# A change to a kernel

A Trainium2 kernel in raw Bass. Each change is traced through the code before it is run; then its result is given, and at the end why.

## The inputs

From the reference program:

~~~python
D_MODEL = 1024
BATCH = 1
SEQ = 512
DEPTH = 2
ATT_HEADS = 8
ATT_HEAD_DIM = 64
ATT_WIDTH = ATT_HEADS * ATT_HEAD_DIM
DILATED_PATTERNS = ((128, 1), (512, 4), (2048, 16))
ATT_BLOCK = 128
ROPE_THETA = 500000.0
ROPE_DIM = ATT_HEAD_DIM // 4
MLSTM_HEADS = 4
MLSTM_HEAD_DIM = 128
MLSTM_WIDTH = MLSTM_HEADS * MLSTM_HEAD_DIM
MLSTM_CHUNK = 64
CONV_WIDTH = 4
FORGET_BIAS = 3.0
D_FF = 4 * D_MODEL
NORM_EPS = 1e-6
COL_AQ = 0
COL_AK = COL_AQ + ATT_WIDTH
COL_AV = COL_AK + ATT_WIDTH
COL_MQ = COL_AV + ATT_WIDTH
COL_MK = COL_MQ + MLSTM_WIDTH
COL_MV = COL_MK + MLSTM_WIDTH
COL_MO = COL_MV + MLSTM_WIDTH
COL_MI = COL_MO + MLSTM_WIDTH
COL_MF = COL_MI + MLSTM_HEADS
COL_GA = COL_MF + MLSTM_HEADS
COL_GB = COL_GA + D_MODEL
D_IN = COL_GB + D_MODEL
GRID_W = 64
CTX_LEN = 256
N_MIXERS = 4
Q_BLOCK = 128
ROPE_BASE = 10000.0
EPS = 1e-6
F32 = jnp.float32
MLA_HEADS = 16
MLA_Q_RANK = 384
MLA_KV_RANK = 256
MLA_NOPE = 64
MLA_ROPE = 32
MLA_V = 64
MLA_WIDTH = MLA_HEADS * MLA_V
def setup_inputs(seed=0):
    out = dict(first_inputs(seed))
    for name, value in second_inputs(seed + 1).items():
        if name != "x":
            out[name + "_2"] = value
    return out
def setup_inputs(seed=0):
    import zlib
    import numpy as np
    out = dict(_drawn_inputs(seed))
    spreads = {}
    factors = {'conv_b': 5.617,
     'mlstm_norm_w': 2.667,
     'ada_b_2': 2.739,
     'mla_q_norm_2': 8.0,
     'mla_w_uq_2': 3.212,
     'mla_kv_norm_2': 8.0,
     'gla_b_gf_2': 6.236,
     'gla_b_gb_2': 7.545,
     'gla_o_norm_2': 5.84}
    for name, (base, spread) in spreads.items():
        noise = np.random.default_rng([zlib.crc32(name.encode()), seed]).standard_normal(out[name].shape)
        drawn = base * np.exp(spread * noise) if base else spread * noise
        out[name] = __import__('jax').numpy.asarray(drawn.astype(out[name].dtype))
    for name, factor in factors.items():
        out[name] = (out[name] * factor).astype(out[name].dtype)
    return out
~~~

## The kernel

This version passes the check below. Parts that the changes do not touch are left out, as marked.

~~~python
from contextlib import ExitStack
import numpy as np
import concourse.bass as bass
from concourse import mybir
P = 128
F32 = mybir.dt.float32
F32R = mybir.dt.float32r
I32 = mybir.dt.int32
ALU = mybir.AluOpType
ACT = mybir.ActivationFunctionType
AX_X = mybir.AxisListType.X
SEQ, CTX, DM = 512, 256, 1024
XT, CT, KT = SEQ // P, CTX // P, DM // P
T = XT + CT
DEPTH = 2
# ... lines 16 to 33 left out
C_ID, C_ATT, C_TRI, C_UP, C_ONES, C_NSEL, C_SEL2, C_AX, C_INV, C_LOW, C_END = (
# ... lines 35 to 37 left out
B_GATE, NORM_G, Q_NORM, KV_NORM, COND, O_NORM, COLS_END = 136, 168, 184, 187, 189, 205, 207
def constants():
# ... lines 40 to 46 left out
    c[:, C_UP:C_UP + P] = p[:, None] <= p[None, :]
    c[:, C_LOW:C_LOW + P] = p[:, None] >= p[None, :]
    c[:, C_ONES:C_ONES + P] = 1.0
# ... lines 50 to 56 stand in the diff
        at = C_AX + t * 64
        for half, pos in enumerate((tok // 64, tok % 64)):
            ang = (pos[t * P:(t + 1) * P, None].astype(np.float32) * inv).astype(np.float32)
            co, si = np.cos(ang), np.sin(ang)
            c[:, at + half * 16:at + half * 16 + 16] = np.concatenate([co, co], 1)
            c[:, at + 32 + half * 16:at + 48 + half * 16] = np.concatenate([-si, si], 1)
    c[:, C_INV:C_INV + 8] = (np.float32(ROPE_THETA) ** (-np.arange(0, 16, 2, dtype=np.float32) / 16))
    return c
LAST = "the last one so far"
class Signal:
    def __init__(self, sem, step=1):
        self.sem, self.step, self.count, self.value = sem, step, 0, {}
    def of(self, key=None):
        self.count += self.step
        self.value[key] = self.count
        return self.sem, self.step
    def also(self, key):
        self.value[key] = self.count
    def count_again(self):
        self.count = 0
    def when(self, key):
        return self.sem, self.count if key is LAST else self.value.get(key)
# ... lines 79 to 82 left out
    def of(self, key):
        i = self.n % len(self.sems)
        self.n += 1
        self.counts[i] += 16
        self.value[key] = (self.sems[i], self.counts[i])
        return self.sems[i], 16
# ... lines 89 to 101 left out
    def then_inc(self, sem, by):
        return self
    def wait_ge(self, sem, value):
        return self
# ... lines 106 to 113 left out
    def wait_ge(self, signal, key):
        sem, value = signal.when(key)
        if self.counting:
            return
        assert value is not None, key
        if value > self.past.get(sem.name, 0):
            self.e.wait_ge(sem, value)
            self.past[sem.name] = value
# ... lines 122 to 129 left out
        self.hi, self.lo = hi, lo
def woven(*streams):
    live = list(streams)
    while live:
        for entry in list(live):
            for _ in range(entry[1]):
                if next(entry[0], live) is live:
                    live.remove(entry)
                    break
                yield
def run(*streams):
    for _ in woven(*streams):
        pass
class Signals:
    def __init__(self, nc, ctx):
# ... lines 145 to 148 left out
        def done(name):
            return kept(Signal(ctx.enter_context(nc.semaphore(name))))
        def landed(name, n):
            return kept(Landings([ctx.enter_context(nc.semaphore(f"{name}{i}")) for i in range(n)]))
        self.setup_load = landed("setup_load", 6)
        self.rows_load = landed("rows_load", 3)
# ... lines 155 to 160 stand in the diff
        self.context_load = landed("context_load", 1)
        self.row_load = landed("row_load", 2)
        self.gate_w_load = landed("gate_w_load", 2)
        self.out_store = landed("out_store", 4)
# ... lines 165 to 168 left out
        self.w_lo = done("w_lo")
        self.product = done("product")
# ... lines 171 to 174 left out
        self.square = done("square")
# ... lines 176 to 179 left out
        self.normed = done("normed")
# ... lines 181 to 185 left out
        self.qk_turned = done("qk_turned")
# ... lines 187 to 209 left out
        self.if_turned = done("if_turned")
        self.gate_pe = done("gate_pe")
        self.gate_dve = done("gate_dve")
        self.gate_act = done("gate_act")
        self.mod_product = done("mod_product")
# ... lines 215 to 222 stand in the diff
        self.decay_sum = done("decay_sum")
        self.decay = done("decay")
# ... lines 225 to 237 left out
        self.added = done("added")
        self.relu = done("relu")
        self.hidden_hi = done("hidden_hi")
        self.hidden_lo = done("hidden_lo")
# ... lines 242 to 289 left out
class Layout:
    def place(self, name, shape, dt=F32):
        self.at = (self.at + 31) // 32 * 32
        t = self.nc.alloc_sbuf_tensor_at(name, list(shape), dt, offset=self.at)
        self.at += int(np.prod(shape[1:])) * 4
        assert self.at <= 229344, (name, self.at)
        return t
    def split(self, name, shape):
        return Split(self.place(name + "_hi", shape, F32R), self.place(name + "_lo", shape, F32R))
    def view(self, name, shape, offset, dt=F32):
        return self.nc.alloc_sbuf_tensor_at(name, list(shape), dt, offset=offset)
    def __init__(self, nc):
        self.nc, self.at = nc, 16512
        place, split = self.place, self.split
        self.cst_at = self.at
        self.cst = place("constant_columns", [P, C_END])
        self.cols = place("feature_columns", [P, 256])
# ... lines 307 to 321 left out
    def kept_tiles(self):
        place = self.place
        self.end = self.at = 229344 - 2048
# ... lines 325 to 332 stand in the diff
        self.pos_f = place("positions_f", [P, XT])
        self.at = self.base + 2 * DM * 4
        self.slab += [place(f"row_slab{i}", [P, P]) for i in (1, 2)]
    def layer_tiles(self):
        place, split = self.place, self.split
        self.at = self.base
# ... lines 339 to 353 left out
        self.tok = [place(f"token_tile{i}", [P, 512]) for i in range(2)]
# ... lines 355 to 362 left out
        self.at = att_at
# ... lines 364 to 369 left out
        self.at = qk_end
        self.gbt = place("gate_b", [P, 8, SEQ])
        self.at = self.base
        self.mixed = split("mixed", [P, 8, SEQ])
        assert self.at <= qk_end
        self.out_junk = self.view("out_junk", [P, DM], pm_at)
        self.at = self.base
        self.up = [split(f"hidden{i}", [P, 8, SEQ]) for i in range(2)]
# ... lines 378 to 384 stand in the diff
        self.norm_row = place("between_gain_row", [P, DM])
        self.ctx_res = place("context_residual", [P, CT, DM])
        self.between_junk = self.view("between_junk", [P, DM], self.base)
    def mla_tiles(self):
        place, split = self.place, self.split
        self.at = self.base
        self.hc = split("hc", [P, KT, CTX])
# ... lines 392 to 401 left out
        self.at = body
# ... lines 403 to 406 left out
        self.at = lat_at
        self.cq = split("cq", [P, 3, 768])
        self.ckv = split("ckv", [P, 2, 768])
        self.at = self.hx_at
        self.mla_qT, self.mla_kT = (split(f"mla_{n}", [NOPE + LROPE, 4, 768]) for n in ("qT", "kT"))
        assert self.at <= self.after_hc
        self.at = body
# ... lines 414 to 420 left out
        self.at = self.hx_at
        self.mla_oT = split("mla_oT", [P, KT, 768])
        assert self.at <= self.after_hc
        self.at = out_at
# ... lines 425 to 429 left out
        place, split = self.place, self.split
        self.at = self.after_hc
# ... lines 432 to 438 left out
        self.at = kept
        self.gk = place("gla_k", [P, GH, 768])
        self.cum = [place("gla_decay_fwd", [P, GH, T, GC + 1]), place("gla_decay_bwd", [P, GH, T, GC + 1])]
        end = self.at
        self.at = self.after_hc
        self.lin = place("gla_gate_lin", [P, 2, GH, 768])
        self.at = end
# ... lines 446 to 449 left out
        self.at = self.base
        self.g_gate = place("gla_gate", [P, XT, DM])
        assert self.at <= self.after_hc
        self.at = end
# ... lines 454 to 456 left out
        self.at = self.end
# ... lines 458 to 460 left out
        self.at = self.hx_at
# ... lines 462 to 470 left out
        self.at = end
# ... lines 472 to 476 left out
class Kernel(Layout):
    def __init__(self, nc, ins, out, ctx):
        super().__init__(nc)
        self.ins, self.out = ins, out
        self.S = Signals(nc, ctx)
        self.ps = ctx.enter_context(nc.psum_tensor("ps", [P, 8, 512], F32))
        self.gate_rows = nc.dram_tensor("mod_gate_rows", (DEPTH, 2, DM), F32, kind="Internal").ap()
        self.plan = sum((self.layer_plan(l) for l in range(DEPTH)), []) + self.second_plan()
# ... lines 485 to 487 left out
    def units(self, name, a, c0, n=512, k0=0, kn=8, per=4):
        v = a.rearrange("(k p) n -> p k n", p=P)
        if kn <= per:
            return [(name, v[:, k0:k0 + kn, c0:c0 + n], kn, n)]
        return [(f"{name}.{i}", v[:, k0 + i * per:k0 + (i + 1) * per, c0:c0 + n], per, n) for i in range(kn // per)]
    def layer_plan(self, l):
        w = {n: self.ins[n][l] for n in ("w_in", "w_proj_att", "w_proj_mlstm", "w_out", "w_ff1", "w_ff2")}
        units, plan = self.units, []
# ... lines 496 to 503 stand in the diff
        for g in range(2):
            plan += units(f"gb{g}.{l}", w["w_in"], COL_GB + 512 * g)
        for g in range(2):
            plan += units(f"pm{g}.{l}", w["w_proj_mlstm"], 512 * g, kn=4)
        for g in range(2):
            plan += units(f"wo{g}.{l}", w["w_out"], 512 * g)
# ... lines 510 to 515 left out
    def second_plan(self):
        ins, plan = self.ins, []
# ... lines 518 to 535 left out
    def halves(self, name):
        return [(f"{name}.{i}", 4 * i) for i in range(2)]
    def weights(self, name):
        i = self.unit_at[name]
        _, _, k, n = self.plan[i]
        w = self.w[i % 2]
        return i, k, *(part[:, 0:k * n].rearrange("p (k n) -> p k n", k=k) for part in (w.hi, w.lo))
    def staged(self, i):
        _, _, k, n = self.plan[i]
        return self.stage[i % 2][:, 0:k * n].rearrange("p (k n) -> p k n", k=k)
    def sp_weights(self, q):
        for i, (_, src, _, _) in enumerate(self.plan):
# ... lines 548 to 550 left out
    def act_split(self, q):
        S, i = self.S, self.hi_made
        if i == len(self.plan):
            return
        _, _, hi, _ = self.weights(self.plan[i][0])
        q.wait_ge(S.w_load, i)
        if i >= 2:
            q.wait_ge(S.product, ("unit", i - 2))
        q.e.activation(hi, self.staged(i), ACT.Copy).then_inc(*S.w_hi.of(i))
        self.hi_made += 1
    def dve_split(self, q):
        S, i = self.S, self.lo_made
        if i == len(self.plan):
            return
        _, _, hi, lo = self.weights(self.plan[i][0])
        q.wait_ge(S.w_hi, i)
        q.e.tensor_tensor(lo, self.staged(i), hi.bitcast(F32), ALU.subtract).then_inc(*S.w_lo.of(i))
        self.lo_made += 1
# ... lines 569 to 580 left out
    def pe_bank(self, q, b):
        for signal, key in self.full.get(b, ()):
            q.wait_ge(signal, key)
# ... lines 584 to 588 left out
    def pe_tokens(self, q, key, names, srcs, n, banks, emptied, need=None):
        S = self.S
        for u, (name, k0) in enumerate(names):
            i, kn, hi, lo = self.weights(name)
            end = u == len(names) - 1
            for j, (src, t) in enumerate(srcs):
                out = self.ps[:, banks[j], 0:n]
                q.wait_ge(S.w_lo, i)
                if u == 0:
                    self.pe_bank(q, banks[j])
                if need:
                    need(k0 + kn - 1, j)
                tok = slice(t * P, (t + 1) * P)
                for k in range(kn):
                    last = self.mm3(q.e, out, (src.hi[:, k0 + k, tok], src.lo[:, k0 + k, tok]), (hi[:, k, :], lo[:, k, :]),
                                    u == 0 and k == 0, end and k == kn - 1)
                if end or j == len(srcs) - 1:
                    last.then_inc(*S.product.of((key, j, end)))
                if j == len(srcs) - 1:
                    S.product.also(("unit", i))
                if end:
                    self.full[banks[j]] = emptied(j)
                yield end, j
    def pe_features(self, q, key, names, srcs, banks, emptied, need=None, m_tiles=4, feat=P):
        S, width = self.S, len(srcs)
        for u, (name, k0) in enumerate(names):
            i, kn, hi, lo = self.weights(name)
# ... lines 616 to 639 left out
    def dve_norm_scale(self, q, st, n, width, diag, squares, at=0):
        S, r = self.S, self.tiny[:, at:at + n]
# ... lines 642 to 651 left out
    def act_norm_scale(self, q, st, n, at=0):
        S, r = self.S, self.tiny[:, at:at + n]
# ... lines 654 to 659 left out
        S, n = self.S, 0
# ... lines 661 to 673 left out
    def act_norm(self, q, st, dst, n, kt, gain, banks, at=0):
        S, i = self.S, 0
# ... lines 676 to 685 left out
    def dve_norm(self, q, st, dst, n, width, diag, gain, banks, squares, at=0):
        S, i = self.S, 0
# ... lines 688 to 701 left out
    def act_modulated_norm(self, q, i, tmps):
        S, st, pieces = self.S, ("mod", i), self.modulated()
        gain, shift = self.mod_gain[i], self.mod_shift[i]
# ... lines 705 to 709 left out
        for n, (k, lo, m, dst, c) in enumerate(pieces):
# ... lines 711 to 719 left out
    def dve_modulated_norm(self, q, i, tmps, diag, squares):
        S, st, pieces = self.S, ("mod", i), self.modulated()
        gain, shift = self.mod_gain[i], self.mod_shift[i]
# ... lines 723 to 729 left out
        for n, (k, lo, m, dst, c) in enumerate(pieces):
# ... lines 731 to 756 left out
        S = self.S
# ... lines 758 to 762 left out
        S = self.S
# ... lines 764 to 773 left out
        S, (at, n) = self.S, self.SLAB_AT[s]
# ... lines 775 to 778 left out
        self.full[7] = [(S.columns, s)]
    def dve_columns(self, q, s):
        S, (at, n) = self.S, self.SLAB_AT[s]
# ... lines 782 to 784 left out
        S, work, pos_f = self.S, self.rope_work, self.pos_f
# ... lines 786 to 824 left out
        S, work = self.S, self.rope_work
# ... lines 826 to 828 left out
    MAIN, SIDE = (0, 1, 2, 3), (4, 5, 6, 7)
# ... lines 830 to 834 left out
        S, st = self.S, ("mix", l)
# ... lines 836 to 845 left out
        S, st = self.S, ("mix", l)
# ... lines 847 to 864 left out
        S = self.S
# ... lines 866 to 877 left out
        S = self.S
# ... lines 879 to 895 left out
        S, srcs, late = self.S, [(self.hx, t) for t in range(XT)], None
# ... lines 897 to 904 left out
        S, b, z = self.S, self.SIDE[t], self.tok[t % 2]
# ... lines 906 to 910 left out
        self.full[b] = [(S.qk_copied, (l, name, t))]
    def act_qkv(self, q, l):
        S, late = self.S, None
# ... lines 914 to 923 left out
        S, wide = self.S, lambda ap, n: ap.unsqueeze(1).broadcast_to([P, AH, n])
# ... lines 925 to 963 left out
        S, (i, h) = self.S, self.ATT[u]
# ... lines 965 to 969 left out
        self.full[b] = [(S.att_min, (l, u))]
    def pe_att_turn(self, q, l, u):
        S, (i, h) = self.S, self.ATT[u]
# ... lines 973 to 977 left out
        self.full[6] = [(S.att_copied_dve if h % 2 else S.att_copied_act, (l, u))]
    def pe_att_values(self, q, l, u):
        S, (i, h) = self.S, self.ATT[u]
# ... lines 981 to 987 left out
        self.full[7] = [(S.att_y, (l, u))]
# ... lines 989 to 1007 left out
        S, (i, h) = self.S, self.ATT[u]
# ... lines 1009 to 1016 left out
        S, (i, h) = self.S, self.ATT[u]
# ... lines 1018 to 1023 left out
    def dve_att_values(self, q, l, u):
        S, (i, h) = self.S, self.ATT[u]
# ... lines 1026 to 1033 left out
        if h == AH - 1:
            tok = slice(i * P, (i + 1) * P)
# ... lines 1036 to 1050 left out
        S, (i, h) = self.S, self.ATT[u]
# ... lines 1052 to 1055 left out
        S, (i, h) = self.S, self.ATT[u]
# ... lines 1057 to 1062 left out
    def act_att_values(self, q, l, u):
        S, (i, h) = self.S, self.ATT[u]
        if h == AH - 1:
            tok = slice(i * P, (i + 1) * P)
# ... lines 1067 to 1069 left out
        S, toks, X = self.S, [(self.hx, SEQ)], [(self.hx, t) for t in range(XT)]
# ... lines 1071 to 1074 left out
        for _ in self.pe_tokens(q, ("mv", l), self.halves(f"mv.{l}"), X, 512, self.MAIN, lambda t: [(S.mv, (l, t))]):
            yield
        for _ in self.pe_tokens(q, ("mo", l), self.halves(f"mo.{l}"), X, 512, self.MAIN, lambda t: [(S.mo, (l, t))]):
            yield
        for _ in self.pe_features(q, ("mif", l), [(f"mif.{l}", 0)], toks, self.MAIN, lambda m: [(S.if_raw, l)], None, 1, 2 * MH):
# ... lines 1080 to 1086 left out
        self.full[1] = [(S.gate_dve, (l, "if"))]
        yield
    def act_mlstm_inputs(self, q, l):
        S = self.S
# ... lines 1091 to 1098 left out
        for _ in self.act_units(q, [f"mif.{l}"], 1):
# ... lines 1100 to 1105 left out
        S, n = self.S, 4 * g + m
# ... lines 1107 to 1117 left out
        S = self.S
# ... lines 1119 to 1131 left out
        S, s, acc = self.S, self.conv_in[n % 2], self.mqk[:, n, :]
# ... lines 1133 to 1139 left out
    def dve_mlstm_inputs(self, q, l):
        S, late = self.S, None
# ... lines 1142 to 1147 left out
        for end, t in self.dve_units(q, self.halves(f"mv.{l}"), XT):
# ... lines 1149 to 1158 left out
        for end, t in self.dve_units(q, self.halves(f"mo.{l}"), XT):
# ... lines 1160 to 1164 left out
        for _ in self.dve_units(q, [f"mif.{l}"], 1):
# ... lines 1166 to 1168 left out
        q.wait_ge(S.if_turned, l)
        q.e.tensor_tensor(self.gates[:, 0:2, :].rearrange("p g (t h) -> p t g h", t=XT),
                          self.ps[:, 1, 0:2 * MH * XT].rearrange("p (t g h) -> p t g h", t=XT, g=2), bias, ALU.add).then_inc(*S.gate_dve.of((l, "if")))
        yield
    def act_mqk_silu(self, q, l):
        S = self.S
# ... lines 1175 to 1264 stand in the diff
        q.e.activation(G(2), G(1), ACT.Abs).then_inc(*S.act.of())
        q.wait_ge(S.act, LAST)
        q.e.activation(G(2), G(2), ACT.Exp, scale=-1.0).then_inc(*S.act.of())
        q.wait_ge(S.act, LAST)
        q.e.activation(G(2), G(2), ACT.Ln, bias=1.0).then_inc(*S.gate_act.of((l, "log")))
        yield
        yield
        yield
        q.wait_ge(S.gate_dve, (l, "floor"))
        q.e.activation(G(7), G(7), ACT.Exp, scale=-1.0).then_inc(*S.gate_act.of((l, "floor")))
        yield
    def dve_mlstm_gates(self, q, l):
        S, gates, G = self.S, self.gates, lambda j: self.gates[:, j, :]
        q.wait_ge(S.gate_act, (l, "log"))
        q.e.scalar_tensor_tensor(G(3), G(1), 0.0, G(2), ALU.min, ALU.subtract)
        q.e.memset(gates[:, 4, 0:4], 0.0).then_inc(*S.dve.of())
        for t in range(1, XT):
            q.wait_ge(S.dve, LAST)
            q.e.tensor_tensor(gates[:, 4, 4 * t:4 * t + 4], gates[:, 4, 4 * t - 4:4 * t], gates[:, 3, 4 * t - 4:4 * t], ALU.add).then_inc(*S.dve.of())
        S.dve.also((l, "before"))
        yield
        q.wait_ge(S.gate_pe, (l, "sums"))
        q.e.tensor_copy(G(5), self.ps[:, 2, 0:16]).then_inc(*S.gate_dve.of((l, "sums")))
        q.wait_ge(S.gate_dve, (l, "sums"))
        q.e.tensor_tensor(G(6), G(0), G(5), ALU.subtract).then_inc(*S.gate_dve.of((l, "rest")))
        yield
        q.wait_ge(S.gate_pe, (l, "rows"))
        q.wait_ge(S.zeroed, l)
        q.e.tensor_tensor_scan(self.mrow[:, :], self.ps[0:MH, 3, :], self.zrow[:, :], 0.0, ALU.max, ALU.max).then_inc(*S.gate_dve.of((l, "row")))
        yield
        q.wait_ge(S.gate_pe, (l, "back"))
        q.e.tensor_tensor(G(7), self.ps[:, 2, 0:16], G(5), ALU.add).then_inc(*S.gate_dve.of((l, "floor")))
        yield
    def pe_mlstm_gates(self, q, l):
        S, gates, G = self.S, self.gates, lambda j: self.gates[:, j, :]
        q.wait_ge(S.dve, (l, "before"))
        q.wait_ge(S.setup_load, "constants")
        self.pe_bank(q, 2)
        q.e.matmul(self.ps[:, 2, 0:16], self.cst[:, C_UP:C_UP + P], G(3), start=True, stop=False)
        q.e.matmul(self.ps[:, 2, 0:16], self.cst[:, C_ONES:C_ONES + P], G(4), start=False, stop=True).then_inc(*S.gate_pe.of((l, "sums")))
        self.full[2] = [(S.gate_dve, (l, "sums"))]
        yield
        q.wait_ge(S.gate_dve, (l, "rest"))
        self.pe_bank(q, 3)
        for t in range(XT):
            last = q.e.transpose(self.ps[0:MH, 3, t * P:(t + 1) * P], gates[:, 6, 4 * t:4 * t + 4], self.ident)
        last.then_inc(*S.gate_pe.of((l, "rows")))
        self.full[3] = [(S.gate_dve, (l, "row"))]
        yield
        q.wait_ge(S.gate_dve, (l, "row"))
        self.pe_bank(q, 2)
        for t in range(XT):
            last = q.e.transpose(self.ps[:, 2, 4 * t:4 * t + 4], self.mrow[:, t * P:(t + 1) * P], self.ident[0:MH, 0:MH])
        last.then_inc(*S.gate_pe.of((l, "back")))
        self.full[2] = [(S.gate_dve, (l, "floor"))]
        yield
# ... lines 1321 to 1341 stand in the diff
        for t in range(XT):
            q.e.tensor_tensor(self.mo[:, t, :], self.mo[:, t, :], self.nrow[:, 0:512], ALU.mult).then_inc(*S.gated_gain.of((l, t)))
    def pe_mlstm(self, q, l):
        S = self.S
        for h in range(MH):
            q.wait_ge(S.gate_dve, (l, "row"))
            self.pe_bank(q, 4)
# ... lines 1349 to 1382 left out
    def act_mlstm(self, q, l):
        S, rs = self.S, self.tiny[:, 100:100 + XT * MH]
# ... lines 1385 to 1400 left out
        for t in range(XT):
            yield
            q.wait_ge(S.ym_turned, (l, t))
            q.e.activation(self.y_m.hi[:, 0:4, t * P:(t + 1) * P], self.ps[:, 4 + t, :].rearrange("p (g t) -> p g t", g=4),
# ... lines 1405 to 1412 stand in the diff
            for j in range(XT):
                w, size = self.E[n % 2], (XT - j) * P
# ... lines 1415 to 1421 left out
                q.e.tensor_tensor(w[:, 0:P], w[:, 0:P], self.cst[:, C_TRI:C_TRI + P], ALU.add).then_inc(*S.decay_sum.of((l, h, j)))
# ... lines 1423 to 1430 left out
            for half in range(2):
                o2 = self.ps[:, 6 + half, 0:258].rearrange("p (i d) -> p i d", i=2)
                floor = self.gates[:, 7, :].rearrange("p (t h) -> p t h", h=MH)[:, 2 * half:2 * half + 2, h]
                q.wait_ge(S.mlstm_values, (l, h, half))
                q.e.tensor_scalar(den, o2[:, :, MHD], -1.0, None, ALU.mult).then_inc(*S.dve.of())
                q.wait_ge(S.dve, LAST)
                q.e.tensor_tensor(den, o2[:, :, MHD], den, ALU.max).then_inc(*S.dve.of())
                q.wait_ge(S.gate_act, (l, "floor"))
                q.wait_ge(S.dve, LAST)
# ... lines 1440 to 1458 left out
        for t in range(XT):
# ... lines 1460 to 1465 left out
            tok = slice(t * P, (t + 1) * P)
# ... lines 1467 to 1474 left out
        S, X = self.S, [(self.hx, SEQ)]
# ... lines 1476 to 1482 left out
        S = self.S
# ... lines 1484 to 1495 left out
        S = self.S
# ... lines 1497 to 1519 left out
        S = self.S
# ... lines 1521 to 1527 left out
        S, st = self.S, ("mlp", l)
# ... lines 1529 to 1542 left out
        S = self.S
# ... lines 1544 to 1547 left out
    def dve_mixing(self, q, l):
        S = self.S
        for g in range(2):
            for end, m in self.dve_units(q, [f"pm{g}.{l}"], 4):
# ... lines 1552 to 1560 left out
                q.e.tensor_tensor(self.mixed.lo[:, k, :], part, self.mixed.hi[:, k, :].bitcast(F32), ALU.subtract).then_inc(*S.mixed_lo.of((l, k)))
        for g in range(2):
            for end, t in self.dve_units(q, self.halves(f"wo{g}.{l}"), XT):
                if end:
                    part = self.x[:, t, g * 512:(g + 1) * 512]
                    q.wait_ge(*self.made(("wo", l, g), t))
                    q.e.tensor_tensor(part, self.ps[:, 4 * g + t, :], part, ALU.add).then_inc(*S.added.of((l, "wo", g, t)))
    def after_mlp(self, l):
        return ("mix", l + 1) if l + 1 < DEPTH else "between"
    def pe_mlp(self, q, l):
        S = self.S
        run((self.pe_norm(q, ("mlp", l), self.x_tiles(), KT, self.mlp_diag, range(8)), 1))
        for c in range(5):
            for g in range(2 * (c < 4)):
# ... lines 1575 to 1587 stand in the diff
                    if end:
                        n = 8 * c + 4 * g + m
                        r = self.relu[n % 2]
                        if n >= 2:
                            q.wait_ge(S.hidden_lo, (l, n - 2))
# ... lines 1593 to 1595 left out
                        if c >= 2:
                            q.wait_ge(S.product, ("unit", self.unit_at[f"f2.{l}.{c - 2}.1.1"]))
                        q.e.activation(self.up[c % 2].hi[:, 4 * g + m, :], r[:, :], ACT.Square).then_inc(*S.hidden_hi.of((l, n)))
            for g in range(2 * (c > 0)):
# ... lines 1600 to 1605 stand in the diff
        run((self.dve_norm(q, st, self.hx, XT, DM, self.mlp_diag, gain, range(8), lambda: q.wait_ge(S.square, (st, XT - 1))), 1))
        for c in range(5):
            for g in range(2 * (c < 4)):
                for end, m in self.dve_units(q, self.halves(f"f1.{l}.{c}.{g}"), 4):
                    if end:
# ... lines 1611 to 1615 left out
                        q.wait_ge(S.dve, LAST)
                        q.e.tensor_tensor(U.lo[:, 4 * g + m, :], s[:, :], U.hi[:, 4 * g + m, :].bitcast(F32),
                                          ALU.subtract).then_inc(*S.hidden_lo.of((l, n)))
            for g in range(2 * (c > 0)):
                for end, t in self.dve_units(q, self.halves(f"f2.{l}.{c - 1}.{g}"), XT):
                    if end:
# ... lines 1622 to 1627 stand in the diff
        q.e.dma_start(self.ctx_res[:, :, :], self.ins["ctx_2"][0].rearrange("(t p) d -> p t d", p=P)).then_inc(*S.context_load.of(0))
        q.e.dma_start(self.norm_row[:, :], self.ins["final_norm_w"].partition_broadcast(P)).then_inc(*S.row_load.of("between"))
    def act_between(self, q):
        S, st = self.S, ("mod", 0)
        for t in range(CT):
            q.wait_ge(S.context_load, 0)
            q.wait_ge(S.product, ("unit", self.unit_at["f2.1.3.1.1"]))
# ... lines 1635 to 1639 left out
        for t in range(XT):
            q.wait_ge(S.added, ("between", t))
            q.wait_ge(S.square, (st, t - 1 if t else XT + CT - 1))
            q.e.activation(self.between_junk[:, :], self.x[:, t, :], ACT.Square, accum_out=self.tiny[:, t:t + 1]).then_inc(*S.square.of((st, t)))
    def dve_between(self, q):
        S = self.S
        self.dve_norm_scale(q, "between", XT, DM, None, lambda: q.wait_ge(S.square, ("between", XT - 1)))
        q.wait_ge(S.dve, LAST)
        q.wait_ge(S.row_load, "between")
        for t in range(XT):
            q.e.scalar_tensor_tensor(self.x[:, t, :], self.x[:, t, :], self.tiny[:, t:t + 1], self.norm_row[:, :], ALU.mult,
                                     ALU.mult).then_inc(*S.added.of(("between", t)))
# ... lines 1652 to 1676 left out
        S = self.S
        for name, lo, w in self.LATENTS:
# ... lines 1679 to 1681 left out
        S = self.S
        for name, lo, w in self.LATENTS:
# ... lines 1684 to 1689 left out
        for name, lo, w in self.LATENTS:
# ... lines 1691 to 1694 left out
        S = self.S
        for name, lo, hi in (("cq", 0, QR), ("ckv", QR, QR + KVR)):
# ... lines 1697 to 1703 left out
        S = self.S
        for name, lo, hi, at, dst, gain in self.latent_pieces():
# ... lines 1706 to 1754 left out
    def dve_axial(self, q, src, dst, t, heads, done, key):
# ... lines 1756 to 1761 left out
        for f in range(2):
            for half in range(2):
                a, b = f * 16 + 8 * half, f * 16 + 8 * (1 - half)
                last = q.e.tensor_tensor(tmp[:, :, a:a + 8], src[:, :, b:b + 8], si[:, f, half, :].unsqueeze(1).broadcast_to([P, heads, 8]), ALU.mult)
# ... lines 1766 to 1839 left out
    def turned_tile(self, name, t):
        dst, tok = self.mla_qT if name == "uq" else self.mla_kT, slice(t * P, (t + 1) * P)
# ... lines 1842 to 2056 left out
    def pe_gla_gates(self, q):
        S, both = self.S, [(self.hx, SEQ), (self.hc, CTX)]
# ... lines 2059 to 2146 left out
    def pe_keys_queries(self, q):
        S, both = self.S, [(self.hx, SEQ), (self.hc, CTX)]
# ... lines 2149 to 2281 left out
    CHUNKS = [(0, ch, ch == XT - 1) for ch in range(XT)] + [(1, ch, ch == 0) for ch in reversed(range(XT))]
# ... lines 2283 to 2315 left out
    def kd_free(self, q, h, n):
# ... lines 2317 to 2321 left out
        d, ch, _ = self.CHUNKS[m if m < XT - 1 else m + 1]
        q.wait_ge(self.S.state_product, (h, d, ch))
    def before_chunk(self, n):
        d, ch, _ = self.CHUNKS[n]
# ... lines 2326 to 2458 left out
    def act_gla_output(self, q):
# ... lines 2460 to 2464 left out
        for t in range(XT):
            if t + 1 < XT:
                self.act_gate_silu(q, t + 1)
            for odd in range(2):
                gain = self.cols[:, O_NORM + odd:O_NORM + odd + 1]
# ... lines 2470 to 2498 left out
    def dve_gla_output(self, q):
# ... lines 2500 to 2507 left out
        for t in range(XT):
# ... lines 2509 to 2514 left out
            for odd in range(2):
                gain = self.cols[:, O_NORM + odd:O_NORM + odd + 1]
                tok = slice(t * P, (t + 1) * P)
# ... lines 2518 to 2525 left out
    def dve_output_product(self, q, g):
        S = self.S
        for end, t in self.dve_units(q, self.halves(f"gla_o{g}"), XT):
            if end:
# ... lines 2530 to 2535 left out
                q.e.tensor_tensor(self.x[:, t, sl], self.x[:, t, sl], z[:, :], ALU.add).then_inc(*S.added.of(("gla", g, t)))
# ... lines 2537 to 2539 left out
    def dve_final(self, q, t):
# ... lines 2541 to 2546 left out
        q.wait_ge(S.dve, LAST)
        q.e.scalar_tensor_tensor(self.x[:, t, :], self.x[:, t, :], r, self.final_row[:, :], ALU.mult, ALU.mult).then_inc(*S.added.of(("final", t)))
    def sp_store(self, q):
        S = self.S
        for t in range(XT):
            q.wait_ge(S.added, ("final", t))
# ... lines 2553 to 2559 left out
    def pool_program(self, q):
        self.pool_setup(q)
        for l in range(DEPTH):
            self.pool_layer_start(q, l)
# ... lines 2564 to 2572 stand in the diff
        self.pool_scan(q)
        self.pool_gla_output(q)
    def pe_program(self, q):
        self.full = {}
        self.pe_columns(q, 0)
        for l in range(DEPTH):
# ... lines 2579 to 2661 left out
def build(nc, ins, out):
    with ExitStack() as ctx:
# ... lines 2664 to 2669 left out
        def _(e):
            k.sp_program(Queue(e, False))
        @block.gpsimd
        def _(e):
            k.pool_program(Queue(e, False))
        @block.scalar
        def _(e):
            k.act_program(Queue(e, False))
        @block.vector
        def _(e):
            k.dve_program(Queue(e, False))
        @block.tensor
        def _(e):
# ... lines 2683 to 2688 left out
def kernel(**inputs):
# ... lines 2690 to 2694 left out
    arrays, ins = {}, {}
# ... lines 2696 to 2698 left out
    for name, a in arrays.items():
        ins[name[3:]] = nc.dram_tensor(name, a.shape, _mybir.dt.from_np(a.dtype), kind="ExternalInput").ap()
# ... lines 2701 to 2704 left out
~~~

## The check

Each version is built for the chip and then run in the instruction-level simulator with its race detector on. The run must end, and the outputs must be finite and agree with the reference within bounds. A version can fail by a data race, a semaphore race, a deadlock, NaN or inf, wrong values, a read of memory that it has not written, or a refusal by the build. The simulator fills memory that was never written with NaN and refuses most reads of bytes that still belong to an earlier tile.

## Change 1, to the kernel above

~~~diff
--- before.py
+++ after.py
@@ -50,7 +50,7 @@
     for h in range(MH):
         c[h, C_NSEL + h * P:C_NSEL + (h + 1) * P] = -1.0
     for r in range(2):
-        c[[r, 2 + r, 4], C_SEL2 + r] = 1.0
+        c[[r, 32 + r, 64 + r, 96 + r, 2], C_SEL2 + r] = 1.0
     inv = (10000.0 ** (-np.arange(8, dtype=np.float32) / 8)).astype(np.float32)
     tok = np.arange(SEQ)
     for t in range(XT):
@@ -155,6 +155,7 @@
         self.position_load = landed("position_load", 1)
         self.w_load = landed("w_load", 4)
         self.bias_load = landed("bias_load", 2)
+        self.ada_load = landed("ada_load", 1)
         self.ada_row_load = landed("ada_row_load", 2)
         self.gate_store = landed("gate_store", 2)
         self.norm_row_load = landed("norm_row_load", 2)
@@ -215,8 +216,8 @@
         self.mod_copied = done("mod_copied")
         self.mod_turned = done("mod_turned")
         self.mod_columns = done("mod_columns")
-        self.cond_hi = done("cond_hi")
-        self.cond_lo = done("cond_lo")
+        self.cond = done("cond")
+        self.cond_zeroed = done("cond_zeroed")
         self.out_gate = done("out_gate")
         self.gated_gain = done("gated_gain")
         self.max_spread = done("max_spread")
@@ -325,8 +326,6 @@
         self.slab = [place("row_slab0", [P, P])]
         self.mod_gain = [place(f"mod_gain{i}", [P, 2, 8]) for i in range(DEPTH)]
         self.mod_shift = [place(f"mod_shift{i}", [P, 2, 8]) for i in range(DEPTH)]
-        self.cond = place("silu_cond", [P, KT, 2])
-        self.cond_split = place("silu_cond_split", [P, KT, 4], F32R)
         self.mod_cols = place("mod_cols", [P, 2, 16])
         self.rope_work = place("rope_work", [P, 6, XT, 8])
         self.pos_i = place("positions", [P, XT], I32)
@@ -378,7 +377,11 @@
         self.relu = [place(f"relu{i}", [P, SEQ]) for i in range(2)]
         self.sq = [place(f"relu_sq{i}", [P, SEQ]) for i in range(2)]
         self.mlp_junk = place("mlp_junk", [P, DM])
+        diag_at = (self.at + 31) // 32 * 32
         self.mlp_diag = place("mlp_diag", [P, XT, P])
+        self.cond = self.view("silu_cond", [P, KT, 32], diag_at)
+        self.ada_row = [self.view(f"ada_row{i}", [P, 512], diag_at - 4096 + 2048 * i) for i in range(2)]
+        self.ada_stage = place("ada_stage", [P, 4, 512])
         mlp_end = self.at
         self.at = self.top = self.end - (CT + 1) * DM * 4
         assert mlp_end <= self.top
@@ -496,8 +499,6 @@
         for n, c0 in (("aq", COL_AQ), ("ak", COL_AK), ("av", COL_AV), ("mqk0", COL_MQ), ("mqk1", COL_MQ + 512), ("mv", COL_MV), ("mo", COL_MO)):
             plan += units(f"{n}.{l}", w["w_in"], c0)
         plan += units(f"mif.{l}", w["w_in"], COL_MI, 8, per=8)
-        for g in range(6):
-            plan += units(f"ada{l}.{g}", self.ins["ada_w_2"][l], 512 * g)
         for g in range(2):
             plan += units(f"ga{g}.{l}", w["w_in"], COL_GA + 512 * g)
             plan += units(f"pa{g}.{l}", w["w_proj_att"], 512 * g, kn=4)
@@ -1175,90 +1176,6 @@
         for part in range(2):
             q.wait_ge(S.conv_taps, (l, 7))
             q.e.activation(self.mqk[:, 4 * part:4 * part + 4, :], self.mqk[:, 4 * part:4 * part + 4, :], ACT.Silu).then_inc(*S.mqk.of((l, part)))
-    def pe_modulation(self, q, i):
-        S, both = self.S, self.cond_split
-        sel = self.cst[0:5, C_SEL2:C_SEL2 + 2]
-        for g in range(6):
-            b, b2, r = g % 2, 1 - g % 2, self.tok[(9 + g) % 2]
-            for u in range(2):
-                n, kn, hi, lo = self.weights(f"ada{i}.{g}.{u}")
-                q.wait_ge(S.w_lo, n)
-                q.wait_ge(S.cond_lo, i)
-                if u == 0:
-                    self.pe_bank(q, b)
-                for k in range(4):
-                    q.e.matmul(self.ps[0:4, b, :], both[:, 4 * u + k, :], hi[:, k, :], start=(u == 0 and k == 0), stop=False)
-                    last = q.e.matmul(self.ps[0:4, b, :], both[:, 4 * u + k, :], lo[:, k, :], start=False, stop=(u == 1 and k == 3))
-                last.then_inc(*S.product.of(("ada", i, g, u)))
-                S.product.also(("unit", n))
-                yield
-            self.full[b] = [(S.mod_copied, (i, g))]
-            yield
-            q.wait_ge(S.mod_copied, (i, g))
-            q.wait_ge(S.ada_row_load, (i, g))
-            q.wait_ge(S.setup_load, "constants")
-            self.pe_bank(q, b2)
-            if g < 4:
-                for m in range(4):
-                    last = q.e.matmul(self.ps[:, b2, 2 * m:2 * m + 2], r[0:5, m * P:(m + 1) * P], sel, start=True, stop=True)
-            else:
-                last = q.e.matmul(self.ps[0:2, b2, :], sel, r[0:5, :], start=True, stop=True)
-            last.then_inc(*S.mod_turned.of((i, g)))
-            self.full[b2] = [(S.mod_columns, (i, g))]
-    def act_modulation(self, q, i):
-        S, cond, both = self.S, self.cond, self.cond_split
-        if i:
-            q.wait_ge(S.cond_lo, i - 1)
-        q.e.activation(cond[:, :, :], self.cols[:, COND:COND + 16].rearrange("p (c k) -> p k c", c=2), ACT.Silu).then_inc(*S.act.of())
-        q.wait_ge(S.act, LAST)
-        q.e.activation(both[:, :, 0:2], cond[:, :, :], ACT.Copy).then_inc(*S.cond_hi.of(i))
-        for g in range(6):
-            for u in range(2):
-                self.act_split(q)
-                yield
-            r = self.tok[(9 + g) % 2]
-            q.wait_ge(S.product, ("ada", i, g, 1))
-            self.mod_row_free(q, i, g)
-            q.e.activation(r[0:4, :], self.ps[0:4, g % 2, :], ACT.Copy).then_inc(*S.mod_copied.of((i, g)))
-            yield
-    def mod_row_free(self, q, l, g):
-        S = self.S
-        if g == 0:
-            q.wait_ge(S.qk_turned, (l, "ak", 3))
-        elif g == 1:
-            q.wait_ge(S.if_turned, l)
-        else:
-            q.wait_ge(S.mod_turned, (l, g - 2))
-    def dve_modulation(self, q, i):
-        S, both, mod, gain, shift = self.S, self.cond_split, self.mod_cols, self.mod_gain[i], self.mod_shift[i]
-        q.wait_ge(S.cond_hi, i)
-        q.e.tensor_tensor(both[:, :, 2:4], self.cond[:, :, :], both[:, :, 0:2].bitcast(F32), ALU.subtract).then_inc(*S.cond_lo.of(i))
-        for g in range(6):
-            b2, r = 1 - g % 2, self.tok[(9 + g) % 2]
-            for u in range(2):
-                self.dve_split(q)
-                yield
-            yield
-            q.wait_ge(S.mod_turned, (i, g))
-            if g < 4:
-                q.e.tensor_copy(mod[:, :, 4 * g:4 * g + 4], self.ps[:, b2, 0:8].rearrange("p (m c) -> p c m", m=4)).then_inc(*S.mod_columns.of((i, g)))
-            else:
-                q.e.tensor_copy(r[0:2, :], self.ps[0:2, b2, :]).then_inc(*S.mod_columns.of((i, g)))
-        ng = self.cols[:, NORM_G + 8 * i:NORM_G + 8 * i + 8]
-        q.wait_ge(S.mod_columns, (i, 3))
-        q.e.tensor_copy(shift[:, :, :], mod[:, :, 0:8])
-        q.e.tensor_scalar(gain[:, :, :], mod[:, :, 8:16], 1.0, None, ALU.add).then_inc(*S.dve.of())
-        q.wait_ge(S.dve, LAST)
-        q.e.tensor_tensor(gain[:, :, :], gain[:, :, :], ng.unsqueeze(1).broadcast_to([P, 2, 8]), ALU.mult).then_inc(*S.dve.of())
-    def pool_modulation(self, q, i):
-        S = self.S
-        for g in range(6):
-            r = self.tok[(9 + g) % 2]
-            self.mod_row_free(q, i, g)
-            q.e.dma_start(r[4:5, :], self.ins["ada_b_2"][i, 512 * g:512 * g + 512].unsqueeze(0)).then_inc(*S.ada_row_load.of((i, g)))
-            if g >= 4:
-                q.wait_ge(S.mod_columns, (i, g))
-                q.e.dma_start(self.gate_rows[i][:, (g - 4) * 512:(g - 3) * 512], r[0:2, :]).then_inc(*S.gate_store.of((i, g)))
     def act_mlstm_gates(self, q, l):
         S, G = self.S, lambda j: self.gates[:, j, :]
         q.wait_ge(S.gate_dve, (l, "if"))
@@ -1321,21 +1238,20 @@
         yield
     def pe_filler(self, q, l):
         yield from self.pe_mlstm_inputs(q, l)
-        yield from woven((self.pe_modulation(q, l), 2), (self.pe_mlstm_gates(q, l), 1))
+        yield from self.pe_mlstm_gates(q, l)
     def act_filler(self, q, l):
         yield from self.act_mlstm_inputs(q, l)
         self.act_mqk_silu(q, l)
-        yield from woven((self.act_modulation(q, l), 2), (self.act_mlstm_gates(q, l), 1))
+        yield from self.act_mlstm_gates(q, l)
     def dve_filler(self, q, l):
         yield from self.dve_mlstm_inputs(q, l)
-        yield from woven((self.dve_modulation(q, l), 2), (self.dve_mlstm_gates(q, l), 1))
+        yield from self.dve_mlstm_gates(q, l)
     P_AT = (0, 512, 896, 1152)
     def pool_mlstm(self, q, l):
         S = self.S
         q.wait_ge(S.y_turned, (l, XT - 1))
         q.wait_ge(S.y_hi, (l, XT - 1))
         q.wait_ge(S.y_lo, (l, XT - 1))
-        q.wait_ge(S.gate_store, (l, 5))
         q.e.dma_start(self.nrow[:, 0:512], self.ins["mlstm_norm_w"][l, :].partition_broadcast(P)).then_inc(*S.norm_row_load.of(l))
         q.wait_ge(S.norm_row_load, l)
         q.wait_ge(S.out_gate, l)
@@ -1405,8 +1321,6 @@
                            ACT.Identity).then_inc(*S.ym_hi.of((l, t)))
     def dve_mlstm(self, q, l):
         S, rs, den = self.S, self.tiny[:, 100:100 + XT * MH], self.tiny[:, 96:98]
-        q.wait_ge(S.gate_store, (l, 5))
-        q.wait_ge(S.gate_store, (l, 4))
         n = 0
         for h in range(MH):
             yield
@@ -1575,13 +1489,17 @@
                 run((self.pe_features(q, ("f1", l, c, g), self.halves(f"f1.{l}.{c}.{g}"), [(self.hx, SEQ)], self.MAIN,
                                       lambda m, c=c, g=g: [(S.relu, (l, 8 * c + 4 * g + m))], self.need_norm(q, ("mlp", l))), 1))
             for g in range(2 * (c > 0)):
-                run((self.pe_tokens(q, ("f2", l, c - 1, g), self.halves(f"f2.{l}.{c - 1}.{g}"), [(self.up[(c - 1) % 2], t) for t in range(XT)], 512,
-                                    self.SIDE, lambda t, c=c, g=g: [(S.added, (l, c - 1, g, t))],
-                                    lambda k, j, c=c: q.wait_ge(S.hidden_lo, (l, 8 * (c - 1) + 7))), 1))
+                product = self.pe_tokens(q, ("f2", l, c - 1, g), self.halves(f"f2.{l}.{c - 1}.{g}"), [(self.up[(c - 1) % 2], t) for t in range(XT)], 512,
+                                         self.SIDE, lambda t, c=c, g=g: [(S.added, (l, c - 1, g, t))],
+                                         lambda k, j, c=c: q.wait_ge(S.hidden_lo, (l, 8 * (c - 1) + 7)))
+                for n, _ in enumerate(product):
+                    if n % XT == XT - 1:
+                        self.pe_modulation(q, l, 4 * (c - 1) + 2 * g + n // XT)
     def act_mlp(self, q, l):
         S = self.S
         gain = self.cols[:, NORM_MLP + 8 * l:NORM_MLP + 8 * l + 8]
         run((self.act_norm(q, ("mlp", l), self.hx, XT, KT, gain, range(8)), 1))
+        self.act_condition(q, l)
         for c in range(5):
             for g in range(2 * (c < 4)):
                 for end, m in self.act_units(q, self.halves(f"f1.{l}.{c}.{g}"), 4):
@@ -1600,6 +1518,8 @@
                 for end, t in self.act_units(q, self.halves(f"f2.{l}.{c - 1}.{g}"), XT):
                     if end and c == 4 and g == 1:
                         self.act_square(q, self.after_mlp(l), t, self.x[:, t, :], self.mlp_junk, (S.added, (l, 3, 1, t)))
+                    if t == XT - 1:
+                        self.act_modulation(q, l, 4 * (c - 1) + 2 * g + end)
     def dve_mlp(self, q, l):
         S, st = self.S, ("mlp", l)
         gain = self.cols[:, NORM_MLP + 8 * l:NORM_MLP + 8 * l + 8]
@@ -1622,6 +1542,84 @@
                         part = self.x[:, t, g * 512:(g + 1) * 512]
                         q.wait_ge(*self.made(("f2", l, c - 1, g), t))
                         q.e.tensor_tensor(part, self.ps[:, 4 + t, :], part, ALU.add).then_inc(*S.added.of((l, c - 1, g, t)))
+                    if t == XT - 1:
+                        self.dve_modulation(q, l, 4 * (c - 1) + 2 * g + end)
+    def pe_modulation(self, q, l, n):
+        S = self.S
+        if n and n % 2 == 0 and n <= 12:
+            g = n // 2 - 1
+            b, r, sel = 2 + g % 2, self.ada_row[g % 2], self.cst[:, C_SEL2:C_SEL2 + 2]
+            q.wait_ge(S.mod_copied, (l, g))
+            q.wait_ge(S.ada_row_load, (l, g))
+            self.pe_bank(q, b)
+            if g < 4:
+                for m in range(4):
+                    last = q.e.matmul(self.ps[:, b, 2 * m:2 * m + 2], r[:, m * P:(m + 1) * P], sel, start=True, stop=True)
+            else:
+                last = q.e.matmul(self.ps[0:2, b, :], sel, r[:, :], start=True, stop=True)
+            last.then_inc(*S.mod_turned.of((l, g)))
+            self.full[b] = [(S.mod_columns, (l, g))]
+        if n < 12:
+            g, half = n // 2, n % 2
+            q.wait_ge(S.ada_load, (l, n))
+            q.wait_ge(S.cond, l)
+            if half == 0:
+                self.pe_bank(q, g % 2)
+            for k in range(4):
+                last = q.e.matmul(self.ps[32 * k:32 * k + 32, g % 2, :], self.cond[:, 4 * half + k, :], self.ada_stage[:, k, :],
+                                  start=(half == 0), stop=(half == 1), tile_position=(0, 32 * k))
+            last.then_inc(*S.mod_product.of((l, n)))
+            if half:
+                self.full[g % 2] = [(S.mod_copied, (l, g))]
+    def mod_row_free(self, q, l, g):
+        S = self.S
+        if g >= 4:
+            q.wait_ge(S.mod_turned, (l, g - 2))
+        elif g >= 2:
+            q.wait_ge(S.mod_turned, (l, g - 2))
+    def act_condition(self, q, l):
+        S = self.S
+        q.wait_ge(S.cond_zeroed, l)
+        q.e.activation(self.cond[:, :, 0:2], self.cols[:, COND:COND + 16].rearrange("p (c k) -> p k c", c=2), ACT.Silu).then_inc(*S.cond.of(l))
+    def act_modulation(self, q, l, n):
+        S, g = self.S, n // 2
+        if n < 12 and n % 2:
+            q.wait_ge(S.mod_product, (l, n))
+            self.mod_row_free(q, l, g)
+            q.e.activation(self.ada_row[g % 2][:, :], self.ps[:, g % 2, :], ACT.Copy).then_inc(*S.mod_copied.of((l, g)))
+    def dve_modulation(self, q, l, n):
+        S, mod, gain, shift = self.S, self.mod_cols, self.mod_gain[l], self.mod_shift[l]
+        if n and n % 2 == 0 and n <= 12:
+            g = n // 2 - 1
+            b, r = 2 + g % 2, self.ada_row[g % 2]
+            q.wait_ge(S.mod_turned, (l, g))
+            if g < 4:
+                q.e.tensor_copy(mod[:, :, 4 * g:4 * g + 4], self.ps[:, b, 0:8].rearrange("p (m c) -> p c m", m=4)).then_inc(*S.mod_columns.of((l, g)))
+            else:
+                q.e.tensor_copy(r[0:2, :], self.ps[0:2, b, :]).then_inc(*S.mod_columns.of((l, g)))
+            if g == 3:
+                ng = self.cols[:, NORM_G + 8 * l:NORM_G + 8 * l + 8]
+                q.wait_ge(S.mod_columns, (l, 3))
+                q.e.tensor_copy(shift[:, :, :], mod[:, :, 0:8])
+                q.e.tensor_scalar(gain[:, :, :], mod[:, :, 8:16], 1.0, None, ALU.add).then_inc(*S.dve.of())
+                q.wait_ge(S.dve, LAST)
+                q.e.tensor_tensor(gain[:, :, :], gain[:, :, :], ng.unsqueeze(1).broadcast_to([P, 2, 8]), ALU.mult).then_inc(*S.dve.of())
+    def pool_modulation(self, q, l):
+        S = self.S
+        q.wait_ge(S.normed, (("mlp", l), KT - 1, 0))
+        q.e.memset(self.cond[:, :, :], 0.0).then_inc(*S.cond_zeroed.of(l))
+        w = self.ins["ada_w_2"][l].rearrange("(k p) n -> p k n", p=P)
+        for g in range(6):
+            for half in range(2):
+                if 2 * g + half:
+                    q.wait_ge(S.mod_product, (l, 2 * g + half - 1))
+                q.e.dma_start(self.ada_stage[:, :, :], w[:, 4 * half:4 * half + 4, 512 * g:512 * g + 512]).then_inc(*S.ada_load.of((l, 2 * g + half)))
+            r = self.ada_row[g % 2]
+            q.wait_ge(S.mod_copied, (l, g))
+            q.e.dma_start(r[2:3, :], self.ins["ada_b_2"][l, 512 * g:512 * g + 512].unsqueeze(0)).then_inc(*S.ada_row_load.of((l, g)))
+            if g >= 4:
+                q.wait_ge(S.mod_columns, (l, g))
+                q.e.dma_start(self.gate_rows[l][:, (g - 4) * 512:(g - 3) * 512], r[0:2, :]).then_inc(*S.gate_store.of((l, g)))
     def pool_context(self, q):
         S = self.S
         q.wait_ge(S.square, (("mlp", DEPTH - 1), XT - 1))
@@ -2564,9 +2562,10 @@
             for name in ("aq", "ak", "av"):
                 self.pool_bias(q, l, name)
             self.pool_mlstm_inputs(q, l)
+            self.pool_mlstm(q, l)
+            if l == DEPTH - 1:
+                self.pool_context(q)
             self.pool_modulation(q, l)
-            self.pool_mlstm(q, l)
-        self.pool_context(q)
         self.pool_mla_output(q)
         self.pool_gla_start(q)
         self.pool_context_states(q)
~~~

### Trace

1. Hunks in order.
- `C_SEL2` gets ones at rows r, 32+r, 64+r, 96+r and 2.
- `ada_load` is added with one semaphore. `cond_hi`/`cond_lo` become `cond`/`cond_zeroed`.
- `silu_cond` and its split leave the kept tiles. In the MLP tiles `cond` is a view at `diag_at`, `ada_row[0..1]` are views at `diag_at - 4096` and `diag_at - 2048`, and `ada_stage` is placed with 8192 bytes.
- The `ada` units leave the weight plan.
- The old modulation goes, with the filler weaving and the three `gate_store` waits in `pool_mlstm` and `dve_mlstm`.
- PE, ACT and DVE call modulation steps n = 0..15 between f2 units. They use banks 0/1 for products and 2/3 for turns.
- Pool gets a new `pool_modulation` after `pool_mlstm`, and after `pool_context` in the last layer.

2. Selector arithmetic. `cond` is [P, 8, 32], with two live columns and 30 zeroed. The product for k lands on partitions 32k..32k+31, with real rows 32k and 32k+1. ACT copies all 128 partitions, so rows 2..31 are zero, and then the bias DMA fills row 2. Column r of the selector sums rows r, 32+r, 64+r, 96+r and 2, which is four partial sums plus the bias. Contraction blocks 4·half+k cover 0..7 over the two halves. The values agree.

3. Accumulation. For each k, half 0 has `start=True` and half 1 has `stop=True`, in bank g%2, quadrant k. The Trainium skill's PSUM page makes the clear region one bank by the written quadrants, so the four starts do not clear each other. Between n=0 and n=1 PE writes only f2 products in banks 4..7. The group survives. Output start 32k matches `tile_position=(0, 32*k)`, and the operands are fp32 on both sides.

4. Bank reuse. At n=0 `pe_bank(q, 0)` waits for f1's `relu`. After n=1 `full[0]` is `mod_copied (l,0)`. At n=2 the turn goes to bank 2, after its own `pe_bank`, and leaves `mod_columns`. f1 of c=2 then waits for both through `pe_bank`. At n=12 the last turn, g=5, goes to bank 3. There is no open PSUM conflict in the printed lines.

5. Could the queues block?
- Pool loads stage 0, waits for product 0, loads stage 1, then waits `mod_copied (l,0)`. ACT gives that at n=1 after product 1.
- A middle trip is g=4. Pool waits `mod_columns (l,4)` before load 10. At n=10 PE issues turn 4 before its wait on load 10, and DVE copies at n=10. That is live.
- Last trip: `mod_columns (l,5)` comes at n=12 from turn 5, which needs row load 5, issued before that wait.

No cycle appears. `ada_load` has one DMA in flight at a time, because each load waits for the previous product, and that product waited for the previous load.

6. `ada_stage` overwrites. Load n waits `mod_product (l, n-1)`, which closes it. `cond` lies on `mlp_diag`. The memset waits `normed (("mlp", l), KT-1, 0)`, then ACT waits `cond_zeroed`, then PE waits `cond`. The norm bodies are left out; that key plausibly follows the last PE read of the diagonal. The space sum of the MLP tiles cannot be formed from the printed lines.

7. `ada_row` within the six groups. ACT writes row buffer g%2 for g=2 after `mod_turned (l,0)`, and that PE read had waited `ada_row_load (l,0)`. The bias DMA waits `mod_copied`. PE waits `ada_row_load`. For g=4 and 5, DVE overwrites r[0:2] after `mod_turned`, and Pool waits `mod_columns` before the store. The chain up to the issue of the store is ordered.

8. What else lives at those bytes? `self.mlp_junk = place("mlp_junk", [P, DM])` is 1024·4 = 4096 bytes, directly before `diag_at`. So `ada_row[0]` is junk bytes 0..2047 and `ada_row[1]` is bytes 2048..4095, exactly the junk tile. Who writes it? ACT does, in `if end and c == 4 and g == 1: self.act_square(..., self.mlp_junk, (S.added, (l, 3, 1, t)))`, four times, over all 1024 columns.

9. Is the gate-row store finished by then? The store `dma_start(self.gate_rows[l][...], r[0:2, :])` reads `ada_row[0]` for g=4 and `ada_row[1]` for g=5, incrementing `gate_store`. The g=5 store is issued once DVE's n=12 copy is done. ACT's square at unit 3.1.1 waits for `added (l,3,1,0)`, which DVE makes later in its queue. That orders the DVE copy before the square, but not Pool's DMA: DVE does not wait for Pool or for `gate_store` after n=12. PE's last dependence on Pool is `ada_row_load (l,5)`, which precedes the store. The weights come by SP and do not involve it.

10. Could g=4's store be covered through Pool? Pool goes on to load stage 10 after merely issuing that store. A DMA's issue is not its completion; the skill's DMA page says only the full completion count shows that the data has landed and that DMAs are not mutually ordered. So products 10 and 11 do not cover it either. The diff removed the printed waits on `gate_store`, and the MLP code adds none. The body of `act_square` is left out, but its arguments carry only the `added` dependence, and it is unchanged from code where this junk had no link to `gate_store`.

11. Both layers meet this. In layer 0, `after_mlp(0)` is ("mix", 1), so the squares run; in layer 1 they run for "between". The later reader of `gate_rows` may wait for `gate_store`, but that comes after the squares. In time the store has about three f2 units to finish, so the values are likely right; the accesses are still unordered.

12. Weighing. Arithmetic, banks and queue progress all close. The open place is the DMA read of `ada_row[0:2]` against ACT's write of `mlp_junk` over the same bytes, with no wait on `gate_store` between. With the race detector on, layer 0 should report it on any schedule. The forecast is a data race; the residual doubt is a wait in the unprinted `act_square`.

Verdict before the run: it fails with a data race (chance of passing: 12 in 100).

### Result

The version failed with a data race.

~~~text
RaceCondition: Single-core race (core 0)
WRITE(mlp_junk_118) without proper synchronization with prior op READ(ada_row1_122) that updates gate_store1 to 16, but this WRITE only waited on gate_store1 >= 0. The prior op is SDMA packets on SWDGE queue 0 (qPoolDynamic) engines 0,1 (#43 on engine 0).
Prior Instruction I-691 :  PL DMACopy wait:S[mod_columns]>=6 out=[dt.float32@mod_gate_rows_set+512:[[1024, 2], [1, 512]]] in=[dt.float32@ada_row1_122_set:[[512, 2], [1, 512]]] queue=qPoolDynamic mode=Copy oob_is_err=True cce_op=AluOpType.bypass single_packet=False ant_dge_precooked=False  update:S[gate_store1]+=16
Current Instruction I-1668 : ACT Activation wait:S[added]>=37 out=[dt.float32@mlp_junk_118_set:[[1024, 128], [1, 1024]], dt.float32@tiny_52_set:[[256, 128], [1, 1]]] in=[dt.float32@x_residual_53_set:[[4096, 128], [1, 1024]], 0, 1, 0] func=ActivationFunctionType.Square  update:S[square]++1
~~~

## Trying a fix

Step 9 found it: I-691 is layer 0's g=5 store (`mod_columns` 6) reading `ada_row1`; I-1668, waiting only `added` 37, writes `mlp_junk`. The repair must make ACT await `gate_store` (l, 5), and (l, 4) for step 10's identical slip, before the squares.

~~~diff
--- before.py
+++ after.py
@@ -1518,4 +1518,6 @@
                 for end, t in self.act_units(q, self.halves(f"f2.{l}.{c - 1}.{g}"), XT):
                     if end and c == 4 and g == 1:
+                        q.wait_ge(S.gate_store, (l, 4))
+                        q.wait_ge(S.gate_store, (l, 5))
                         self.act_square(q, self.after_mlp(l), t, self.x[:, t, :], self.mlp_junk, (S.added, (l, 3, 1, t)))
                     if t == XT - 1:
~~~

ACT writes the junk only after both stores have completed on their separate semaphores. The stores need DVE's n=12 copy at the latest, whose ACT input is the n=11 copy, so waiting at unit 3.1.1 closes no cycle. No bytes are added, and layer 1 inherits the order. The remaining risk is a second fault hidden behind this one, for example where layer 1 reuses the bytes of `ada_stage`, or in the left-out readers of `gate_rows`. Chance of passing: 79 in 100.

The patched version passed the check.

The pass confirms that ordering the g=5 store before the squares removes the reported race; the patched version was not run on a chip. The wait on (l, 5) is the cure. The wait on (l, 4) is spare order, and "step 10's identical slip" is wrong: stage load 10, counted by PE, already covers the g=4 store's read of its row. Given up is the overlap of the last store with the squares.

## Why change 1 failed

The rule rests on the Trainium skill's DMA page: a transfer's full completion count shows that it is finished, and its issue does not, so the compute that filled a buffer proves nothing about a DMA still reading it. Before the change no gate-row view lay on the junk tile, and the gate rows sat in `tok`, guarded by the removed `gate_store` waits.

A chip could therefore store squares as gate values if the DMA were late: a real hazard, reasoned from the code and not run on a chip.

The trace in hindsight. Steps 8 and 9 decided it. Step 10 is false in "products 10 and 11 do not cover it either": the g=4 store is issued before stage load 10 on the same Pool queue. That load spans 128 partitions and all 16 engines, and PE waits for its full count. Within one ring a later packet's write comes after an earlier packet's read, so the store has finished reading the row by then. The message names only `ada_row1`, which agrees.

Step 11 is loose in "about three f2 units": from n=12 to the first square lie two full units, 3.0.1 and 3.1.0, then tile 0 of 3.1.1. Step 6 guessed at the left-out norm body, and step 10 left `act_square` open; the wait printed in the message settles the latter. The patched version's pass supports the bank and queue checks, and answers the space sum that step 6 left open.

To carry over. When a buffer becomes a view over another tile's bytes, list every later writer of that tile and check that it is ordered after every DMA read of the view, not just after the compute that filled it. The reading DMA's own full count gives that order. So does the full count of a later DMA on the same queue that writes on every engine the read used, but here ACT waited for no DMA behind the last store.
